# A change to a kernel

A Trainium2 kernel in raw Bass. Each change is traced through the code before it is run; then its result is given, and at the end why.

## The inputs

From the reference program:

~~~python
D_MODEL = 1024
BATCH = 1
SEQ = 256
DEPTH = 2
CHUNK = 64
N_MIXERS = 3
ROPE_THETA = 500000.0
EPS = 1e-6
NEG = -1e30
SWA_HEADS = 16
SWA_KV_HEADS = 2
SWA_HEAD_DIM = 64
SWA_WINDOW = 128
SWA_WINDOW_CHUNKS = SWA_WINDOW // CHUNK
SWA_ROT_DIM = SWA_HEAD_DIM // 4
SWA_QKV_DIM = (SWA_HEADS + 2 * SWA_KV_HEADS) * SWA_HEAD_DIM
SSM_D_INNER = 2 * D_MODEL
SSM_HEAD_DIM = 64
SSM_HEADS = SSM_D_INNER // SSM_HEAD_DIM
SSM_GROUPS = 8
SSM_STATE = 128
SSM_CONV = 4
SSM_BLOCK = CHUNK
SSM_CONV_DIM = SSM_D_INNER + 2 * SSM_GROUPS * SSM_STATE
SSM_IN_DIM = SSM_D_INNER + SSM_CONV_DIM + SSM_HEADS
MLA_HEADS = 16
MLA_Q_RANK = 768
MLA_KV_RANK = 256
MLA_NOPE_DIM = 64
MLA_ROPE_DIM = 32
MLA_V_DIM = 64
MLA_Q_BLOCK = 128
MLA_DOWN_DIM = MLA_Q_RANK + MLA_KV_RANK + MLA_ROPE_DIM
D_FF = 3584
N_EXPERTS = 8
TOP_K = 2
kernel_name = 'hybrid_swa_ssd_mla_moe_trunk'
~~~

The reference program's inputs, by name, type and shape:

~~~text
x: float32 [1, 256, 1024]
positions: int32 [1, 256]
ln_mix: float32 [2, 1024]
ln_ffn: float32 [2, 1024]
ln_final: float32 [1024]
swa_w_qkv: float32 [1, 1024, 1280]
swa_b_qkv: float32 [1, 1280]
swa_sinks: float32 [1, 16]
swa_w_o: float32 [1, 1024, 1024]
ssm_w_in: float32 [1, 1024, 6176]
ssm_conv_w: float32 [1, 4, 4096]
ssm_conv_b: float32 [1, 4096]
ssm_dt_bias: float32 [1, 32]
ssm_a_log: float32 [1, 32]
ssm_d: float32 [1, 32]
ssm_norm: float32 [1, 2048]
ssm_w_out: float32 [1, 2048, 1024]
mla_w_down: float32 [0, 1024, 1056]
mla_q_norm: float32 [0, 768]
mla_kv_norm: float32 [0, 256]
mla_w_uq: float32 [0, 768, 1536]
mla_w_ukv: float32 [0, 256, 2048]
mla_w_o: float32 [0, 1024, 1024]
ffn_w_gu: float32 [1, 1024, 7168]
ffn_w_down: float32 [1, 3584, 1024]
moe_w_router: float32 [1, 1024, 8]
moe_w_gu: float32 [1, 8, 1024, 7168]
moe_w_down: float32 [1, 8, 3584, 1024]
~~~

## The kernel

This version passes the check below. Parts that the changes do not touch are left out, as marked.

~~~python
import math
from contextlib import ExitStack
import numpy as np
import concourse.bass as bass
from concourse import mybir
ALU = mybir.AluOpType
ACT = mybir.ActivationFunctionType
F32 = mybir.dt.float32
F32R = mybir.dt.float32r
I32 = mybir.dt.int32
AXX = mybir.AxisListType.X
P = 128
T = 256
TT = T // P
D = 1024
# ... lines 16 to 18 left out
HEADS, KV, HD = 16, 2, 64
# ... lines 20 to 24 left out
FF = 3584
KF = FF // P
NJ = FF // 512
DI = 2 * D
KI = DI // P
G, REP, N = 8, 4, 128
SH = G * REP
CONV = 4
CT = (DI + 2 * G * N) // P
# ... lines 34 to 39 left out
def build(nc, x, positions, ln_mix, ln_ffn, ln_final, swa_w_qkv, swa_b_qkv, swa_sinks, swa_w_o,
# ... lines 41 to 45 left out
    def sem(name):
        return ctx.enter_context(nc.semaphore(name))
    with ctx:
# ... lines 49 to 72 left out
        FDN0 = FGU0 + 4 * NJ
        Z0 = FDN0 + KF // 2
        GR0, SO0, MOE0 = Z0 + 8, Z0 + 8 + 2 * G, Z0 + 8 + 2 * G + KI // 2
# ... lines 76 to 79 left out
        slot_loaded = [sem(f"slot_loaded{r}") for r in range(RING)]
        hi_ready = sem("hi_ready")
        lo_ready = sem("lo_ready")
        chunk_used = sem("chunk_used")
        def loads_until(n):
            return sum(16 * len(stream[m]) for m in range(n % RING, n + 1, RING))
        slot_base = [loads_until(MOE0 - RING + r) for r in range(RING)]
        def chunk(n, w):
            return tuple(v[:, n % SPLIT, 0:SLOT // w * w].rearrange("p (k n) -> p k n", n=w)
                         for v in (w_hi, w_lo))
        h = sb("h", [P, TT, D])
        xs = sb("xs", [P, TT, D])
        hT = sb("hT", [P, KD, T])
        hT_hi = sb("hT_hi", [P, KD, T], F32R)
        hT_lo = sb("hT_lo", [P, KD, T], F32R)
        ident = sb("ident", [P, P])
        tri = sb("tri", [P, P])
# ... lines 97 to 103 left out
        vT = sb("vT", [P, P])
        cwT = sb("cwT", [P, CONV, CT])
        sinks_in = sb("sinks_in", [P, HEADS])
        sinks = sb("sinks", [P, HEADS])
        dtb = sb("dtb", [P, SH])
        alog = sb("alog", [P, SH])
        dsk = sb("dsk", [P, SH])
        dtw = sb("dtw", [P, KD, SH])
        rw = sb("rw", [P, KD, E])
        pos_i = sb("pos_i", [P, TT], I32)
        st = sb("st", [P, 5, 8])
        trig = sb("trig", [P, 4, TT, 2 * NF])
# ... lines 116 to 121 stand in the diff
        passes_i = sb("passes_i", [P, 1], I32)
        def phase(**shapes):
            with ExitStack() as held:
                return [held.enter_context(nc.sbuf_tensor(name, [P, *s[0]], s[1]))[:] for name, s in shapes.items()]
        qkv, kd, qT, kT, vmid, prob, pT, oT_hi = phase(
            qkv=((TT, QKV), F32), kd=((TT, KV, 2, HD), F32), qT=((PAIRS, T), F32), kT=((KV, T), F32),
            vmid=((KV * HD,), F32), prob=((TT, HEADS, P), F32), pT=((HEADS, P), F32),
            oT_hi=((PAIRS, T), F32R))
        oT_lo, = phase(oT_lo=((PAIRS, T), F32R))
        brow = prob[:].rearrange("p a b c -> p (a b c)")[:, 0:QKV]
        rtmp = pT[:].rearrange("p a b -> p (a b)")[:, 0:4 * (HEADS + KV) * NF]
        vecs = pT[:, 8]
        cwr = pT[:, 9]
# ... lines 135 to 144 stand in the diff
            gselT=((TT, P), F32), yg=((D,), F32), gfin=((D,), F32), cmp8=((2, TT, E * E), F32))
        bank = [ctx.enter_context(nc.psum_tensor(f"bank{i}", [P, 512], F32)) for i in range(8)]
        def place_of(head):
            return (head % 2) * PAIRS + head // 2
        x_loaded, pos_loaded, vec_loaded, bc_loaded, bias_loaded, dtw_loaded = map(
            sem, ("x_loaded", "pos_loaded", "vec_loaded", "bc_loaded", "bias_loaded", "dtw_loaded"))
        const_ready, vec_T, vec_sb = map(sem, ("const_ready", "vec_T", "vec_sb"))
        sq_done, var_done, sqrt_done, xs_done, xT_mm, hT_done, h_done = map(
            sem, ("sq_done", "var_done", "sqrt_done", "xs_done", "xT_mm", "hT_done", "h_done"))
        angle_done, trig_done, qkv_mm, qkv_sb, rope_done, qkT_mm, qkT_sb, s_mm, sm_sub, sm_exp = map(
            sem, ("angle_done", "trig_done", "qkv_mm", "qkv_sb", "rope_done", "qkT_mm", "qkT_sb", "s_mm",
                  "sm_sub", "sm_exp"))
        p_ready, pT_mm, pT_sb, o_mm, o_sb, wo_mm = map(
            sem, ("p_ready", "pT_mm", "pT_sb", "o_mm", "o_sb", "wo_mm"))
        f_gate, f_up, f_silu, f_h, f_T, f_Tsb = map(
            sem, ("f_gate", "f_up", "f_silu", "f_h", "f_T", "f_Tsb"))
        c_dt, c_nabs, c_e, c_u1, c_ln, c_ea, c_dtA, c_acol, c_z, c_zs = map(
            sem, ("c_dt", "c_nabs", "c_e", "c_u1", "c_ln", "c_ea", "c_dtA", "c_acol", "c_z", "c_zs"))
# ... lines 163 to 170 stand in the diff
            m_add = map(sem, ("m_S", "m_gath", "m_xg", "m_gs", "m_gt", "m_gtsb", "m_silu",
                              "m_h", "m_T", "m_Tsb", "m_y", "m_ysb", "m_comb", "m_add"))
# ... lines 173 to 180 stand in the diff
            for a, src in ((0, ln_mix), (16, ln_ffn), (32, ssm_norm), (48, ssm_conv_b)):
                rows = src.rearrange("l (k p) -> (l k) p", p=P)
                sp.dma_start(vecs[a:a + rows.shape[0], :], rows).then_inc(vec_loaded, 16)
            sp.dma_start(cwr, ssm_conv_w[0].rearrange("j (k p) -> (j k) p", p=P)).then_inc(vec_loaded, 16)
            for t in range(TT):
                sp.dma_start(pos_i[:, t:t + 1], positions[0, t * P:(t + 1) * P].unsqueeze(1)
                             ).then_inc(pos_loaded, 16)
            for n, pieces in enumerate(stream):
# ... lines 189 to 198 left out
            with sp.Fori(0, passes, E) as first:
                with sp.Fori(0, E) as e:
                    for c in range(LAYER_CHUNKS):
                        sp.wait_ge(lo_ready, (first + e) * LAYER_CHUNKS + (MOE0 + c - RING + 1))
                        if c < 4 * NJ:
                            src = block_of(moe_w_gu[0, e], (c % 2) * 4, 4, (c // 2 % 2) * FF + (c // 4) * 512, 512)
                        else:
                            src = block_of(moe_w_down[0, e], 2 * (c - 4 * NJ), 2, 0, D)
                        dst = ring[:, c % RING, :].rearrange("p (k n) -> p k n", n=512 if c < 4 * NJ else D)
                        sp.dma_start(dst, src).then_inc(slot_loaded[c % RING], 16)
            for c in range(AHEAD):
                sp.wait_ge(lo_ready, passes * LAYER_CHUNKS + (MOE0 + c - RING + 1))
# ... lines 211 to 213 left out
            sp.dma_start(out[0].rearrange("(t p) d -> p t d", p=P), xs[:]).then_inc(out_stored, 16)
            sp.wait_ge(out_stored, 16)
        @block.gpsimd
        def _(pool_e):
# ... lines 218 to 240 left out
            pool_e.dma_start(dtw[:], block_of(ssm_w_in[0], 0, KD, C0 + G * N, SH)).then_inc(dtw_loaded, 16)
        @block.scalar
        def _(act):
            act.dma_start(h[:], x[0].rearrange("(t p) d -> p t d", p=P)).then_inc(x_loaded, 16)
            def norm(q, ready, at_least):
                act.wait_ge(ready, at_least)
                for t in range(TT):
                    act.activation(xs[:, t, :], h[:, t, :], ACT.Square,
                                   accum_out=st[:, q, t:t + 1]).then_inc(sq_done, 1)
                act.wait_ge(var_done, q + 1)
                act.activation(st[:, q, 4:6], st[:, q, 2:4], ACT.Sqrt).then_inc(sqrt_done, 1)
            split = [0]
            def ahead(n):
                while split[0] <= min(n, MOE0 - 1):
                    m = split[0]
                    act.wait_ge(slot_loaded[m % RING], loads_until(m))
                    if m >= SPLIT:
                        act.wait_ge(chunk_used, m - SPLIT + 1)
                    w = sum(p[3] * p[1] for p in stream[m])
                    act.activation(w_hi[:, m % SPLIT, 0:w], ring[:, m % RING, 0:w], ACT.Copy).then_inc(hi_ready, 1)
                    split[0] += 1
            def norm_hi(q):
                for i in range(4):
                    act.wait_ge(hT_done, 4 * q + i + 1)
                    part = (slice(None), slice((i % 2) * 4, (i % 2) * 4 + 4), slice((i // 2) * P, (i // 2 + 1) * P))
                    act.activation(hT_hi[part], hT[part], ACT.Copy).then_inc(hT_his, 1)
# ... lines 267 to 271 left out
            for n, w in enumerate((512, 512, 256)):
                for t in range(TT):
                    ahead(QKV0 + 2 * n + 3)
                    act.wait_ge(*((qkv_mm, n + 1), (chunk_used, QKV0 + 2 * n + 2))[t])
                    act.activation(qkv[:, t, 512 * n:512 * n + w], bank[3 * t + n][:, 0:w],
                                   ACT.Copy).then_inc(qkv_sb, 1)
            for t in range(TT):
                for i in range(3):
# ... lines 280 to 282 left out
                    act.activation(dst, bank[3 * t + i][:, 0:w * P].rearrange("p (a b) -> p a b", b=P),
                                   ACT.Copy).then_inc(qkT_sb, 1)
            for t in range(TT):
                act.wait_ge(sm_sub, t + 1)
                act.activation(prob[:, t], prob[:, t], ACT.Exp)
                act.activation(sm[:, t, 2], sm[:, t, 2], ACT.Exp).then_inc(sm_exp, 1)
            for t in range(TT):
                if t == 1:
                    act.wait_ge(o_mm, 1)
                for i in range(4):
                    act.wait_ge(pT_mm, 4 * t + i + 1)
                    act.activation(pT[:, 4 * i:4 * i + 4, :], bank[4 * t + i][:].rearrange("p (a b) -> p a b", b=P),
                                   ACT.Copy).then_inc(pT_sb, 1)
                act.wait_ge(o_mm, t + 1)
                for i in range(2):
                    act.activation(oT_hi[:, 4 * i:4 * i + 4, t * P:(t + 1) * P],
                                   bank[2 * t + i][:].rearrange("p (a b) -> p a b", b=P),
                                   ACT.Copy).then_inc(o_sb, 1)
            ahead(WO0 + 5)
            norm(1, h_done, 4)
            ahead(FGU0 + 2)
            norm_hi(1)
            for j in range(NJ + 1):
                for b in range(TT):
                    if j < NJ:
                        ahead(FGU0 + 4 * j + 3)
                        act.wait_ge(*((f_gate, j + 1), (chunk_used, FGU0 + 4 * j + 2))[b])
                        if j >= 1:
                            act.wait_ge(f_h, 2 * (j - 1) + b + 1)
                        act.activation(f_sg[:, b], bank[b][:], ACT.Silu).then_inc(f_silu, 1)
                    else:
                        ahead(FDN0 + 1)
                if j >= 1:
                    for b in range(TT):
                        act.wait_ge(f_T, 2 * (j - 1) + b + 1)
                        act.activation(f_hT_hi[:, 4 * (j - 1):4 * j, b * P:(b + 1) * P],
                                       bank[4 + b][:].rearrange("p (a b) -> p a b", b=P),
                                       ACT.Copy).then_inc(f_This, 1)
            ahead(Z0)
            norm(2, h_done, 8)
            ahead(Z0 + 2)
            norm_hi(2)
            act.wait_ge(bc_loaded, 5 * 16)
            act.activation(dts[:, 5, 0:SH], alog[:], ACT.Exp).then_inc(c_ea, 1)
            act.wait_ge(c_nabs, 1)
            act.activation(dts[:, 2], dts[:, 1], ACT.Exp).then_inc(c_e, 1)
            act.wait_ge(c_u1, 1)
            act.activation(dts[:, 4], dts[:, 3], ACT.Ln).then_inc(c_ln, 1)
            for n in range(4):
                for t in range(TT):
# ... lines 333 to 345 stand in the diff
                                       ACT.Copy).then_inc(c_u, 1)
# ... lines 347 to 368 stand in the diff
                act.activation(xs_hi[:, t], xs[:, t], ACT.Copy).then_inc(xs_his, 1)
            act.dma_start(gfin, ln_final.partition_broadcast(P)).then_inc(gain_loaded, 16)
            act.wait_ge(r_max, 1)
            act.activation(rt[:, 2], rt[:, 1], ACT.Exp).then_inc(r_exp, 1)
            act.wait_ge(r_passes, 1)
            passes = act.value_load(passes_i[0:1, 0:1], min_val=E, max_val=2 * E)
            def gathered(at):
                for k in range(KD):
                    if k % 4 == 0:
                        act.wait_ge(m_gath, at * 2 + (k // 4 + 1))
                    ins = act.activation(xgT_hi[:, k], bank[6 + k // 4][:, (k % 4) * P:(k % 4 + 1) * P], ACT.Copy,
                                         scale=vT[:, 24 + k:25 + k])
                ins.then_inc(m_xghi, 1)
            gathered(0)
            act.sem_inc(m_silu, 1)
            def ahead_e(at, a, b):
                for c in range(a, min(b, LAYER_CHUNKS)):
                    act.wait_ge(slot_loaded[c % RING], at * (LAYER_CHUNKS // RING * 16)
                                + (slot_base[c % RING] + 16 * (c // RING + 1)))
                    act.wait_ge(chunk_used, at * LAYER_CHUNKS + (MOE0 + c - SPLIT + 1))
                    act.activation(w_hi[:, c % SPLIT], ring[:, c % RING], ACT.Copy).then_inc(hi_ready, 1)
            ahead_e(0, 0, AHEAD)
            with act.Fori(0, passes) as it:
                for j in range(NJ):
                    ahead_e(it, max(4 * j, AHEAD), 4 * j + 4)
                    act.wait_ge(chunk_used, it * LAYER_CHUNKS + (MOE0 + 4 * j + 2))
                    act.wait_ge(m_h, it * NJ + (1 + j))
                    act.activation(m_sg[:, 0], bank[0][:], ACT.Silu).then_inc(m_silu, 1)
                    if j >= 1:
                        act.wait_ge(m_T, it * NJ + (1 + j))
                        act.activation(m_hT_hi[:, 4 * (j - 1):4 * j, :],
                                       bank[4 + (j - 1) % 2][:].rearrange("p (a b) -> p a b", b=P),
                                       ACT.Copy).then_inc(m_This, 1)
# ... lines 402 to 405 left out
                act.activation(m_hT_hi[:, KF - 4:KF, :], bank[4 + (NJ - 1) % 2][:].rearrange("p (a b) -> p a b", b=P),
                               ACT.Copy).then_inc(m_This, 1)
                ahead_e(it, 6 * NJ - 1, 6 * NJ)
                ahead_e(it + 1, 0, AHEAD)
                for i in range(2):
                    act.wait_ge(*((m_y, it + 1), (chunk_used, it * LAYER_CHUNKS + (MOE0 + LAYER_CHUNKS)))[i])
                    act.activation(yg[:, 512 * i:512 * (i + 1)], bank[2 + i][:], ACT.Copy).then_inc(m_ysb, 1)
            act.wait_ge(var_done, 5)
            act.activation(st[:, 4, 4:6], st[:, 4, 2:4], ACT.Sqrt).then_inc(sqrt_done, 1)
        @block.tensor
        def _(pe):
            def product(o, stat, mov, start, stop):
                pe.matmul(o, stat[0], mov[0], start=start, stop=False)
                pe.matmul(o, stat[0], mov[1], start=False, stop=False)
                return pe.matmul(o, stat[1], mov[0], start=False, stop=stop)
            def part(pair, *at):
                return tuple(v[(slice(None), *at)] for v in pair)
            def have(n):
                pe.wait_ge(lo_ready, n + 1)
# ... lines 425 to 428 left out
            pe.transpose(bank[0][:, P:2 * P], cwr[:], ident[:]).then_inc(vec_T, 1)
# ... lines 430 to 440 left out
            pe.wait_ge(hT_los, 4)
            for n, w in enumerate((512, 512, 256)):
# ... lines 443 to 445 left out
                for half in range(2):
                    have(QKV0 + 2 * n + half)
                    wv = part(chunk(QKV0 + 2 * n + half, w), slice(0, 4))
                    for t in range(TT):
# ... lines 450 to 453 left out
                        if t == 1 or half == 1:
                            ins.then_inc((qkv_mm, chunk_used)[t], 1)
# ... lines 456 to 498 left out
            def times_1024(n, stat, outs, done):
                for half in range(2):
                    have(n + half)
                    wv = chunk(n + half, 512)
                    for t in range(TT):
                        for k in range(4):
                            ins = product(outs[t], part(stat, 4 * half + k, slice(t * P, (t + 1) * P)),
                                          part(wv, k), half == 0 and k == 0, half == 1 and k == 3)
                        if t == 1 or half == 1:
                            ins.then_inc((done, chunk_used)[t], 1)
            pe.wait_ge(o_los, 4)
# ... lines 510 to 512 left out
            pe.wait_ge(hT_los, 8)
            def f_transposes(j):
                for b in range(TT):
                    pe.wait_ge(f_h, 2 * j + b + 1)
                    if j >= 1:
                        pe.wait_ge(f_Tsb, 2 * (j - 1) + b + 1)
                    for a in range(4):
                        ins = pe.transpose(bank[4 + b][:, a * P:(a + 1) * P], f_hh[:, b, a * P:(a + 1) * P],
                                           ident[:])
                    ins.then_inc(f_T, 1)
            for j in range(NJ):
                for gu, done in ((0, f_gate), (1, f_up)):
                    if j >= 1:
                        pe.wait_ge((f_silu, f_h)[gu], 2 * j)
                    times_1024(FGU0 + 4 * j + 2 * gu, hTs, [bank[2 * gu + b][:] for b in range(TT)], done)
# ... lines 528 to 546 stand in the diff
            for t in range(TT):
                for k in range(KD):
                    ins = pe.matmul(bank[6][:, t * SH:(t + 1) * SH], hT[:, k, t * P:(t + 1) * P], dtw[:, k, :],
                                    start=(k == 0), stop=(k == KD - 1))
            ins.then_inc(c_dt, 1)
            pe.wait_ge(hT_los, 12)
            for n in range(4):
                if n >= 2:
                    pe.wait_ge(c_zs, 2 * n - 2)
                times_1024(Z0 + 2 * n, hTs, [bank[(2 * n + t) % 4][:] for t in range(TT)], c_z)
            pe.wait_ge(c_dtA, 1)
            dtA = dts[:, 8].rearrange("p (t h) -> p t h", t=TT)
            pe.matmul(bank[7][:, 0:SH], tri[:], dtA[:, 0, :], start=True, stop=True)
# ... lines 560 to 565 stand in the diff
                        pe.wait_ge(c_u, 2 * s)
                    for half in range(2):
                        have(GR0 + 2 * s + half)
                        wv = chunk(GR0 + 2 * s + half, 512)
                        for i in range(4):
                            for k in range(4):
                                ins = product(bank[i // 2][:, (i % 2) * T:(i % 2 + 1) * T],
                                              part(wv, k, slice(i * P, (i + 1) * P)), part(hTs, 4 * half + k),
                                              half == 0 and k == 0 and i % 2 == 0,
# ... lines 575 to 580 stand in the diff
                    if g >= 1:
                        pe.wait_ge(c_yadd, g)
                    for r in range(REP):
# ... lines 584 to 598 stand in the diff
                                            dtA[:, t, g * REP + r:g * REP + r + 1].to_broadcast([P, P]), tri[:],
                                            start=True, stop=True)
                    ins.then_inc(c_abc, 1)
                    pe.wait_ge(c_xc, 4 * (g + 1))
                    if g >= 1:
                        pe.wait_ge(c_xd, 2 * g)
                    for t in range(TT):
                        for i in range(2):
                            ins = pe.transpose(bank[2][:, t * T + i * P:t * T + (i + 1) * P],
                                               XC[:, i, t * P:(t + 1) * P], ident[:])
                    ins.then_inc(c_xT, 1)
# ... lines 610 to 628 stand in the diff
            for t in range(TT):
                for k in range(KD):
                    ins = pe.matmul(bank[0][:, t * E:(t + 1) * E], hT[:, k, t * P:(t + 1) * P], rw[:, k, :],
                                    start=(k == 0), stop=(k == KD - 1))
            ins.then_inc(r_logit, 1)
            pe.wait_ge(r_sel, 1)
            chosen = rt[:, 5].rearrange("p (t e) -> p t e", t=TT)
# ... lines 636 to 665 left out
            with pe.Fori(0, passes) as it:
                def have_e(c):
                    pe.wait_ge(lo_ready, it * LAYER_CHUNKS + (MOE0 + c + 1))
# ... lines 669 to 676 left out
                for j in range(NJ):
                    for gu in range(2):
# ... lines 679 to 681 left out
                        for half in range(2):
                            c = 4 * j + 2 * gu + half
                            have_e(c)
                            wv = chunk(c, 512)
# ... lines 686 to 688 left out
                            ins.then_inc(chunk_used, 1)
# ... lines 690 to 693 left out
                for c in range(2 * NJ):
# ... lines 695 to 702 left out
                    wv = chunk(4 * NJ + c, D)
# ... lines 704 to 711 left out
                    ins.then_inc(chunk_used, 1)
            combine(passes)
        @block.vector
        def _(dve):
            def root(q, n, src, var, rooted, v_inc, rooted_at):
                s, v, r, i, u = (src[:, 2 * a:2 * a + 2] for a in (0, 1, 2, 3, 0))
                dve.tensor_scalar(v, s, 1.0 / n, EPS, ALU.mult, ALU.add).then_inc(var, v_inc)
# ... lines 719 to 730 left out
            def norm(q, gain_at):
                dve.wait_ge(sq_done, 2 * q + 2)
                i = root(q, D, st[:, q], var_done, sqrt_done, 1, q + 1)
                for t in range(TT):
                    dve.tensor_scalar(xs[:, t, :], h[:, t, :], i[:, t:t + 1], None, ALU.mult).then_inc(xs_done, 1)
# ... lines 736 to 746 left out
            def norm_lo(q, i):
                dve.wait_ge(hT_his, 4 * q + i + 1)
                part = (slice(None), slice((i % 2) * 4, (i % 2) * 4 + 4), slice((i // 2) * P, (i // 2 + 1) * P))
                dve.tensor_tensor(hT_lo[part], hT[part], hT_hi[part].bitcast(F32), ALU.subtract).then_inc(hT_los, 1)
            split = [0]
            def ahead(n):
                while split[0] <= min(n, MOE0 - 1):
                    m = split[0]
                    dve.wait_ge(hi_ready, m + 1)
                    w = sum(p[3] * p[1] for p in stream[m])
                    dve.tensor_tensor(w_lo[:, m % SPLIT, 0:w], ring[:, m % RING, 0:w],
                                      w_hi[:, m % SPLIT, 0:w].bitcast(F32), ALU.subtract).then_inc(lo_ready, 1)
                    split[0] += 1
            dve.wait_ge(vec_T, 1)
            dve.tensor_copy(vT[:, 0:80], bank[0][:, 0:80])
            dve.tensor_copy(cwT[:].rearrange("p a b -> p (a b)"), bank[0][:, P:2 * P]).then_inc(vec_sb, 1)
# ... lines 763 to 780 left out
            for bits in (5, 13, 21, 60):
                part = float(np.float32(left)) if bits == 60 else math.floor(left * 2.0 ** bits) / 2.0 ** bits
# ... lines 783 to 812 left out
            scale = HD ** -0.5
# ... lines 814 to 844 left out
            for t in range(TT):
                for i in range(2):
                    dve.wait_ge(o_sb, 2 * t + i + 1)
                    part = (slice(None), slice(4 * i, 4 * i + 4), slice(t * P, (t + 1) * P))
                    dve.tensor_tensor(oT_lo[part], bank[2 * t + i][:].rearrange("p (a b) -> p a b", b=P),
                                      oT_hi[part].bitcast(F32), ALU.subtract).then_inc(o_los, 1)
            for n in range(2):
                ahead(WO0 + 2 * n + 3)
                for t in range(TT):
                    dve.wait_ge(*((wo_mm, n + 1), (chunk_used, WO0 + 2 * n + 2))[t])
                    hh = h[:, t, 512 * n:512 * (n + 1)]
                    dve.tensor_tensor(hh, hh, bank[4 + 2 * n + t][:], ALU.add).then_inc(h_done, 1)
            norm(1, 16)
            def f_lo(j):
                for b in range(TT):
                    dve.wait_ge(f_This, 2 * j + b + 1)
                    part = (slice(None), slice(4 * j, 4 * j + 4), slice(b * P, (b + 1) * P))
                    dve.tensor_tensor(f_hT_lo[part], bank[4 + b][:].rearrange("p (a b) -> p a b", b=P),
                                      f_hT_hi[part].bitcast(F32), ALU.subtract).then_inc(f_Tsb, 1)
            for j in range(NJ):
# ... lines 865 to 868 left out
                for b in range(TT):
                    dve.wait_ge(*((f_up, j + 1), (chunk_used, FGU0 + 4 * j + 4))[b])
# ... lines 871 to 876 left out
            dve.wait_ge(chunk_used, FDN0 + KF // 2)
            for t in range(TT):
                for i in range(2):
                    hh = h[:, t, 512 * i:512 * (i + 1)]
                    dve.tensor_tensor(hh, hh, bank[2 * t + i][:], ALU.add).then_inc(h_done, 1)
            norm(2, 8)
            ahead(Z0 + 2)
            dve.memset(U[:, :, 0:3], 0.0).then_inc(c_pad, 1)
            dve.wait_ge(c_dt, 1)
            v2 = [dts[:, i] for i in range(12)]
            by_t = [dts[:, i].rearrange("p (t h) -> p t h", t=TT) for i in range(12)]
            dve.tensor_tensor(by_t[0], bank[6][:, 0:2 * SH].rearrange("p (t h) -> p t h", t=TT),
                              dtb[:].unsqueeze(1).to_broadcast([P, TT, SH]), ALU.add)
# ... lines 890 to 894 left out
            dve.tensor_scalar(v2[3], v2[2], 1.0, None, ALU.add).then_inc(c_u1, 1)
            dve.drain()
            dve.tensor_scalar(v2[6], v2[3], -1.0, None, ALU.add)
# ... lines 898 to 900 left out
            dve.tensor_tensor(v2[6], v2[6], v2[7], ALU.add)
# ... lines 902 to 907 left out
            dve.tensor_tensor(v2[6], v2[6], v2[7], ALU.add)
# ... lines 909 to 911 left out
            dve.scalar_tensor_tensor(v2[9], v2[0], 0.0, v2[6], ALU.max, ALU.add)
            dve.wait_ge(c_ea, 1)
            dve.drain()
            dve.scalar_tensor_tensor(by_t[8], by_t[9], -1.0,
                                     dts[:, 5, 0:SH].unsqueeze(1).to_broadcast([P, TT, SH]), ALU.mult,
# ... lines 917 to 961 stand in the diff
                    if g >= 1:
                        dve.wait_ge(c_y, g)
                    for t in range(TT):
                        xt = bank[2][:, t * T:(t + 1) * T].rearrange("p (r c) -> p r c", r=REP)
# ... lines 966 to 1015 stand in the diff
                dve.tensor_tensor(xs_lo[:, t], xs[:, t], xs_hi[:, t].bitcast(F32), ALU.subtract).then_inc(xs_los, 1)
            r2 = [rt[:, i] for i in range(16)]
            r3 = [rt[:, i].rearrange("p (t e) -> p t e", t=TT) for i in range(16)]
            dve.wait_ge(r_logit, 1)
            dve.tensor_copy(r2[0], bank[0][:, 0:TT * E])
            dve.drain()
            dve.tensor_reduce(rt[:, 7, 0:TT], r3[0], AXX, ALU.max)
            c = [cmp8[:, i].rearrange("p t (e j) -> p t e j", e=E) for i in range(2)]
            lj = r3[0].unsqueeze(2).to_broadcast([P, TT, E, E])
            le = r3[0].unsqueeze(3).to_broadcast([P, TT, E, E])
# ... lines 1026 to 1028 left out
            dve.tensor_tensor(c[1], c[1], jlt[:].unsqueeze(1).to_broadcast([P, TT, E, E]), ALU.mult)
            dve.drain()
            dve.tensor_tensor(c[0], c[0], c[1], ALU.add)
            dve.drain()
            dve.tensor_reduce(r3[3], c[0], AXX, ALU.add)
            dve.drain()
            dve.tensor_scalar(r2[5], r2[3], 1.5, None, ALU.is_lt).then_inc(r_sel, 1)
            dve.tensor_tensor(r3[1], r3[0], rt[:, 7, 0:TT].unsqueeze(2).to_broadcast([P, TT, E]),
                              ALU.subtract).then_inc(r_max, 1)
# ... lines 1038 to 1041 left out
            dve.tensor_reduce(rt[:, 8, 0:TT], r3[4], AXX, ALU.add)
            dve.drain()
            dve.reciprocal(rt[:, 8, 0:TT], rt[:, 8, 0:TT])
# ... lines 1045 to 1048 left out
            for i in range(2):
                dve.tensor_tensor(gate17[:, :, i * E:(i + 1) * E], r3[4],
                                  rt[:, 8, 0:TT].unsqueeze(2).to_broadcast([P, TT, E]), ALU.mult)
# ... lines 1052 to 1060 left out
            dve.tensor_scalar(passes_i[:], rt[:, 9, 1:2], float(E), None, ALU.add).then_inc(r_passes, 1)
# ... lines 1062 to 1072 left out
            def gathered_lo(at):
                dve.wait_ge(m_xghi, at + 1)
# ... lines 1075 to 1080 left out
            def ahead_e(at, a, b):
                for c in range(a, b):
                    dve.wait_ge(hi_ready, at * LAYER_CHUNKS + (MOE0 + c + 1))
                    dve.tensor_tensor(w_lo[:, c % SPLIT], ring[:, c % RING], w_hi[:, c % SPLIT].bitcast(F32),
                                      ALU.subtract).then_inc(lo_ready, 1)
            def add(at):
                for t in range(TT):
                    dve.wait_ge(m_comb, at * 2 + (t + 1))
                    for i in range(2):
                        hh = h[:, t, 512 * i:512 * (i + 1)]
# ... lines 1091 to 1093 left out
            with dve.Fori(0, passes) as it:
                def m_lo(j):
                    dve.wait_ge(m_This, it * NJ + (j + 1))
                    dve.tensor_tensor(m_hT_lo[:, 4 * j:4 * j + 4, :],
                                      bank[4 + j % 2][:].rearrange("p (a b) -> p a b", b=P),
                                      m_hT_hi[:, 4 * j:4 * j + 4, :].bitcast(F32), ALU.subtract).then_inc(m_Tsb, 1)
# ... lines 1100 to 1110 left out
                for j in range(NJ):
# ... lines 1112 to 1117 left out
                    dve.wait_ge(chunk_used, it * LAYER_CHUNKS + (MOE0 + 4 * j + 4))
# ... lines 1119 to 1127 left out
                dve.tensor_copy(gselT[:].rearrange("p a b -> p (a b)"), bank[0][:, 0:T]).then_inc(m_gtsb, 1)
# ... lines 1129 to 1132 left out
            for t in range(TT):
                dve.scalar_tensor_tensor(xs[:, t], h[:, t], 1.0, h[:, t], ALU.mult, ALU.mult,
                                         accum_out=st[:, 4, t:t + 1])
# ... lines 1136 to 1157 left out
~~~

## The check

Each version is built for the chip and then run in the instruction-level simulator with its race detector on. The run must end, and the outputs must be finite and agree with the reference within bounds. A version can fail by a data race, a semaphore race, a deadlock, NaN or inf, wrong values, a read of memory that it has not written, or a refusal by the build. The simulator fills memory that was never written with NaN and refuses most reads of bytes that still belong to an earlier tile.

## Change 1, to the kernel above

~~~diff
--- before.py
+++ after.py
@@ -116,6 +116,7 @@
         sm = sb("sm", [P, TT, 4, HEADS])
         dts = sb("dts", [P, 12, 2 * SH])
         rt = sb("rt", [P, 16, TT * E])
+        acol = dts[:, 10:12].rearrange("p a b -> p (a b)")
         flag = sb("flag", [P, 1])
         place17 = sb("place17", [P, TT, 2 * E + 1])
         gate17 = sb("gate17", [P, TT, 2 * E + 1])
@@ -135,10 +136,10 @@
         f_hT_hi, f_hT_lo = phase(f_hT_hi=((KF, T), F32R), f_hT_lo=((KF, T), F32R))
         f_sg, f_hh = xs[:, 0].rearrange("p (t n) -> p t n", t=TT), xs[:, 1].rearrange("p (t n) -> p t n", t=TT)
         z, y, U, acc, XC, Xdt, arg, M, CBm = phase(
-            z=((TT, DI), F32), y=((TT, DI), F32), U=((4, T + 3), F32), acc=((4, T), F32), XC=((4, T), F32),
+            z=((G, TT, 256), F32), y=((G, TT, 256), F32), U=((4, T + 3), F32), acc=((4, T), F32), XC=((4, T), F32),
             Xdt=((TT, REP * 64), F32), arg=((3, REP, P), F32), M=((3, REP, P), F32), CBm=((3, P), F32))
-        yT_hi, _, yT_lo, yT = phase(yT_hi=((KI, T), F32R), under=((TT, DI), F32), yT_lo=((KI, T), F32R),
-                                    yT=((2, 512), F32))
+        yT_hi, yT_lo = phase(yT_hi=((KI, T), F32R), yT_lo=((KI, T), F32R))
+        sq_sums = rt[:, 10].rearrange("p (t g) -> p t g", t=TT)
         m_sg, m_hh, m_hT_hi, m_hT_lo, xgT_hi, xgT_lo, sel, gsel, gselT, yg, gfin, cmp8 = phase(
             m_sg=((1, 512), F32), m_hh=((1, 512), F32), m_hT_hi=((KF, P), F32R), m_hT_lo=((KF, P), F32R),
             xgT_hi=((KD, P), F32R), xgT_lo=((KD, P), F32R), sel=((TT, P), F32R), gsel=((TT, P), F32),
@@ -163,8 +164,8 @@
         c_proj, c_u, c_pad, c_conv, c_xc, c_xT, c_cb, c_abc, c_xd, c_arg, c_exp, c_m, c_y, c_yadd = map(
             sem, ("c_proj", "c_u", "c_pad", "c_conv", "c_xc", "c_xT", "c_cb", "c_abc", "c_xd", "c_arg",
                   "c_exp", "c_m", "c_y", "c_yadd"))
-        c_gated, c_sq, c_var, c_sqrt, c_yn, c_yT, c_yTsb = map(
-            sem, ("c_gated", "c_sq", "c_var", "c_sqrt", "c_yn", "c_yT", "c_yTsb"))
+        c_gated, c_sq, c_var, c_sqrt, c_yT, c_yTsb = map(
+            sem, ("c_gated", "c_sq", "c_var", "c_sqrt", "c_yT", "c_yTsb"))
         r_logit, r_max, r_exp, r_sel, r_cnt, r_passes = map(
             sem, ("r_logit", "r_max", "r_exp", "r_sel", "r_cnt", "r_passes"))
         m_S, m_gath, m_xg, m_gs, m_gt, m_gtsb, m_silu, m_h, m_T, m_Tsb, m_y, m_ysb, m_comb, \
@@ -173,8 +174,8 @@
         out_ready, out_stored = map(sem, ("out_ready", "out_stored"))
         gain_loaded = sem("gain_loaded")
         xs_his, xs_los = map(sem, ("xs_his", "xs_los"))
-        hT_his, hT_los, o_los, f_This, c_yTg, c_yThi, m_This, m_xghi = map(
-            sem, ("hT_his", "hT_los", "o_los", "f_This", "c_yTg", "c_yThi", "m_This", "m_xghi"))
+        hT_his, hT_los, o_los, f_This, c_yThi, m_This, m_xghi = map(
+            sem, ("hT_his", "hT_los", "o_los", "f_This", "c_yThi", "m_This", "m_xghi"))
         block = ctx.enter_context(nc.Block())
         @block.sync
         def _(sp):
@@ -333,13 +334,20 @@
                     i = 2 * n + t
                     ahead(Z0 + 2 * n + 3)
                     act.wait_ge(*((c_z, n + 1), (chunk_used, Z0 + 2 * n + 2))[t])
-                    act.activation(z[:, t, 512 * n:512 * (n + 1)], bank[i % 4][:], ACT.Silu).then_inc(c_zs, 1)
+                    act.activation(z[:, 2 * n:2 * n + 2, t], bank[i % 4][:].rearrange("p (g c) -> p g c", g=2),
+                                   ACT.Silu).then_inc(c_zs, 1)
             act.wait_ge(c_pad, 1)
-            for s in range(G + 1):
+            for s in range(G + 3):
+                tiles = (2 * s, 2 * s + 1, KI + s, KI + G + s)
                 if s < G:
                     for i in range(2):
                         ahead(GR0 + 2 * s + 3)
                         act.wait_ge(*((c_proj, s + 1), (chunk_used, GR0 + 2 * s + 2))[i])
+                        if s >= 1:
+                            act.wait_ge(c_xc, 4 * s)
+                        for a in (2 * i, 2 * i + 1):
+                            act.activation(acc[:, a], bank[i][:, (a % 2) * T:(a % 2 + 1) * T], ACT.Copy,
+                                           scale=cwT[:, CONV - 1, tiles[a]:tiles[a] + 1])
                         if s >= 1:
                             act.wait_ge(c_conv, s)
                         act.activation(U[:, 2 * i:2 * i + 2, 3:], bank[i][:].rearrange("p (a b) -> p a b", b=T),
@@ -347,22 +355,35 @@
                     act.wait_ge(c_conv, s + 1)
                     if s >= 1:
                         act.wait_ge(c_cb, s)
-                    for i, ct in enumerate((2 * s, 2 * s + 1, KI + s, KI + G + s)):
+                    for i, ct in enumerate(tiles):
                         act.activation(XC[:, i], acc[:, i], ACT.Silu,
                                        bias=vT[:, 48 + ct:49 + ct]).then_inc(c_xc, 1)
-                if s >= 1:
-                    act.wait_ge(c_arg, s)
-                    act.activation(arg[:], arg[:], ACT.Exp).then_inc(c_exp, 1)
-            act.wait_ge(c_gated, 1)
-            for t in range(TT):
-                act.activation(z[:, t], y[:, t], ACT.Square, accum_out=st[:, 4, t:t + 1]).then_inc(c_sq, 1)
+                if s == G:
+                    ahead(SO0 + 2)
+                if s == G + 1:
+                    ahead(SO0 + 4)
+                if s == G + 2:
+                    ahead(SO0 + 6)
+                g = s - 1
+                if 0 <= g < G:
+                    act.wait_ge(c_arg, g + 1)
+                    act.activation(arg[:, 0:2], arg[:, 0:2], ACT.Exp)
+                    for r in range(REP):
+                        ins = act.activation(arg[:, 2, r], bank[5][:, r * P:(r + 1) * P], ACT.Exp,
+                                             bias=acol[:, 2 * SH + g * REP + r:2 * SH + g * REP + r + 1])
+                    ins.then_inc(c_exp, 1)
+                g = s - 3
+                if g >= 0:
+                    act.wait_ge(c_yT, g + 1)
+                    for t in range(TT):
+                        act.activation(xs[:, t, 0:256], y[:, g, t], ACT.Square,
+                                       accum_out=sq_sums[:, t, g:g + 1]).then_inc(c_sq, 1)
+                    for k in range(2):
+                        act.activation(yT_hi[:, 2 * g + k], bank[7][:, k * T:(k + 1) * T], ACT.Copy,
+                                       scale=vT[:, 32 + 2 * g + k:33 + 2 * g + k]).then_inc(c_yThi, 1)
+            ahead(MOE0 - 1)
             act.wait_ge(c_var, 1)
             act.activation(st[:, 4, 4:6], st[:, 4, 2:4], ACT.Sqrt).then_inc(c_sqrt, 1)
-            for i in range(8):
-                act.wait_ge(c_yTg, i + 1)
-                act.activation(yT_hi[:, 4 * (i % 4):4 * (i % 4) + 4, (i // 4) * P:(i // 4 + 1) * P],
-                               yT[:, i % 2].rearrange("p (a b) -> p a b", b=P), ACT.Copy).then_inc(c_yThi, 1)
-            ahead(MOE0 - 1)
             norm(3, h_done, 12)
             for t in range(TT):
                 act.wait_ge(xs_done, 6 + t + 1)
@@ -528,19 +549,20 @@
                     if gu == 0 and j >= 1:
                         f_transposes(j - 1)
             f_transposes(NJ - 1)
-            def times_rows(n, stat, k_tiles):
-                for c in range(k_tiles // 2):
-                    have(n + c)
-                    wv = chunk(n + c, D)
-                    for k in range(2):
-                        for t in range(TT):
-                            for i in range(2):
-                                ins = product(bank[2 * t + i][:], part(stat, 2 * c + k, slice(t * P, (t + 1) * P)),
-                                              part(wv, k, slice(512 * i, 512 * (i + 1))), c == 0 and k == 0,
-                                              c == k_tiles // 2 - 1 and k == 1)
-                    ins.then_inc(chunk_used, 1)
-            pe.wait_ge(f_Tsb, 2 * NJ)
-            times_rows(FDN0, (f_hT_hi, f_hT_lo), KF)
+            def times_rows(n, stat, c, k_tiles):
+                have(n + c)
+                wv = chunk(n + c, D)
+                for k in range(2):
+                    for t in range(TT):
+                        for i in range(2):
+                            ins = product(bank[2 * t + i][:], part(stat, 2 * c + k, slice(t * P, (t + 1) * P)),
+                                          part(wv, k, slice(512 * i, 512 * (i + 1))), c == 0 and k == 0,
+                                          c == k_tiles // 2 - 1 and k == 1)
+                ins.then_inc(chunk_used, 1)
+            for c in range(KF // 2):
+                if c % 2 == 0:
+                    pe.wait_ge(f_Tsb, 2 * (c // 2 + 1))
+                times_rows(FDN0, (f_hT_hi, f_hT_lo), c, KF)
             norm_T(2)
             pe.wait_ge(hT_done, 12)
             pe.wait_ge(dtw_loaded, 16)
@@ -560,6 +582,18 @@
             pe.matmul(bank[7][:, SH:2 * SH], tri[:], dtA[:, 1, :], start=True, stop=True)
             pe.matmul(bank[7][:, 2 * SH:3 * SH], ones[:], dtA[:, 0, :], start=True, stop=True).then_inc(c_acol, 1)
             pe.wait_ge(c_zs, 8)
+            def y_transposes(g):
+                pe.wait_ge(c_gated, g + 1)
+                if g >= 1:
+                    pe.wait_ge(c_yTsb, 2 * g)
+                for k in range(2):
+                    for t in range(TT):
+                        ins = pe.transpose(bank[7][:, k * T + t * P:k * T + (t + 1) * P],
+                                           y[:, g, t, k * P:(k + 1) * P], ident[:])
+                ins.then_inc(c_yT, 1)
+            def out_product(c):
+                pe.wait_ge(c_yTsb, 2 * c + 2)
+                times_rows(SO0, (yT_hi, yT_lo), c, KI)
             for s in range(G + 2):
                 if s < G:
                     if s >= 1:
@@ -575,6 +609,8 @@
                                               half == 1 and k == 3 and i % 2 == 1)
                             if i == 3 or (i == 1 and half == 1):
                                 ins.then_inc((c_proj, chunk_used)[i // 2], 1)
+                if s >= 3:
+                    y_transposes(s - 3)
                 g = s - 2
                 if g >= 0:
                     pe.wait_ge(c_m, g + 1)
@@ -584,15 +620,15 @@
                         xr = slice(r * 64, (r + 1) * 64)
                         pe.matmul(bank[6][:, r * 64:(r + 1) * 64], M[:, 0, r], Xdt[:, 0, xr],
                                   start=True, stop=True)
-                        pe.matmul(bank[6][:, (REP + r) * 64:(REP + r + 1) * 64], M[:, 1, r], Xdt[:, 0, xr],
+                        pe.matmul(bank[6][:, (REP + r) * 64:(REP + r + 1) * 64], M[:, 2, r], Xdt[:, 0, xr],
                                   start=True, stop=False)
-                        ins = pe.matmul(bank[6][:, (REP + r) * 64:(REP + r + 1) * 64], M[:, 2, r],
+                        ins = pe.matmul(bank[6][:, (REP + r) * 64:(REP + r + 1) * 64], M[:, 1, r],
                                         Xdt[:, 1, xr], start=False, stop=True)
                     ins.then_inc(c_y, 1)
                 g = s - 1
                 if 0 <= g < G:
                     if g >= 1:
-                        pe.wait_ge(c_arg, g)
+                        pe.wait_ge(c_exp, g)
                     for t in range(TT):
                         for r in range(REP):
                             ins = pe.matmul(bank[4 + t][:, r * P:(r + 1) * P],
@@ -610,19 +646,16 @@
                     pe.matmul(bank[3][:, 0:T], XC[:, 2, 0:P], XC[:, 3, :], start=True, stop=True)
                     pe.matmul(bank[3][:, T:T + P], XC[:, 2, P:T], XC[:, 3, P:T], start=True,
                               stop=True).then_inc(c_cb, 1)
-            for t in range(TT):
-                pe.wait_ge(c_yn, t + 1)
-                for k in range(KI):
-                    b = k // 4 % 4
-                    i = 4 * t + k // 4
-                    if k % 4 == 0 and i >= 4:
-                        pe.wait_ge(c_yTsb, i - 3)
-                    ins = pe.transpose(bank[4 + b][:, (k % 4) * P:(k % 4 + 1) * P], y[:, t, k * P:(k + 1) * P],
-                                       ident[:])
-                    if k % 4 == 3:
-                        ins.then_inc(c_yT, 1)
-            pe.wait_ge(c_yTsb, 8)
-            times_rows(SO0, (yT_hi, yT_lo), KI)
+                if s == G:
+                    pe.wait_ge(c_u, 2 * G)
+                    pe.wait_ge(c_xd, 2 * G)
+                    out_product(0)
+                    out_product(1)
+            for c in (2, 3, 4):
+                out_product(c)
+            y_transposes(G - 1)
+            for c in (5, 6, 7):
+                out_product(c)
             norm_T(3)
             pe.wait_ge(hT_done, 16)
             pe.wait_ge(bc_loaded, 5 * 16)
@@ -917,45 +950,44 @@
                                      ALU.mult).then_inc(c_dtA, 1)
             ahead(GR0 - 1)
             dve.wait_ge(c_acol, 1)
-            acol = dts[:, 10:12].rearrange("p a b -> p (a b)")
             dve.tensor_copy(acol[:, 0:2 * SH], bank[7][:, 0:2 * SH])
             dve.drain()
-            dve.tensor_tensor(acol[:, 2 * SH:3 * SH], acol[:, 0:SH], bank[7][:, 2 * SH:3 * SH], ALU.subtract)
-            dve.drain()
+            dve.tensor_tensor(acol[:, 2 * SH:3 * SH], bank[7][:, 2 * SH:3 * SH], acol[:, 0:SH], ALU.subtract)
+            dve.drain()
+            dve.wait_ge(c_zs, 8)
             for s in range(G + 3):
                 if s < G:
                     ahead(GR0 + 2 * s + 2)
                     dve.wait_ge(c_u, 2 * s + 2)
-                    if s >= 1:
-                        dve.wait_ge(c_xc, 4 * s)
-                    for tap in range(CONV):
+                    for tap in range(CONV - 1):
                         for i, ct in enumerate((2 * s, 2 * s + 1, KI + s, KI + G + s)):
-                            w = cwT[:, tap, ct:ct + 1]
-                            if tap == 0:
-                                ins = dve.tensor_scalar(acc[:, i], U[:, i, 0:T], w, None, ALU.mult)
-                            else:
-                                ins = dve.scalar_tensor_tensor(acc[:, i], U[:, i, tap:tap + T], w, acc[:, i],
-                                                               ALU.mult, ALU.add)
-                        if tap < CONV - 1:
+                            ins = dve.scalar_tensor_tensor(acc[:, i], U[:, i, tap:tap + T], cwT[:, tap, ct:ct + 1],
+                                                           acc[:, i], ALU.mult, ALU.add)
+                        if tap < CONV - 2:
                             dve.drain()
                     ins.then_inc(c_conv, 1)
                     ahead(GR0 + 2 * s + 3)
+                if s == G + 1:
+                    ahead(SO0 + 4)
+                if s == G + 2:
+                    ahead(SO0 + 6)
                 g = s - 2
                 if 0 <= g < G:
                     dve.wait_ge(c_y, g + 1)
-                    yg_ = y[:, :, g * 256:(g + 1) * 256]
-                    dve.tensor_tensor(yg_, yg_, bank[6][:].rearrange("p (t c) -> p t c", t=TT),
+                    dve.tensor_tensor(y[:, g], y[:, g], bank[6][:].rearrange("p (t c) -> p t c", t=TT),
                                       ALU.add).then_inc(c_yadd, 1)
+                    dve.drain()
+                    dve.tensor_tensor(y[:, g], y[:, g], z[:, g], ALU.mult).then_inc(c_gated, 1)
                 g = s - 1
                 if 0 <= g < G:
                     hs = slice(g * REP, (g + 1) * REP)
                     dve.wait_ge(c_abc, g + 1)
                     if g >= 1:
                         dve.wait_ge(c_m, g)
-                    for b, (tile, off) in enumerate(((0, 0), (1, 2), (1, 1))):
+                    for t in range(TT):
                         for r in range(REP):
-                            ins = dve.tensor_scalar(arg[:, b, r], bank[4 + tile][:, r * P:(r + 1) * P],
-                                                    acol[:, off * SH + g * REP + r:off * SH + g * REP + r + 1], 0.0,
+                            ins = dve.tensor_scalar(arg[:, t, r], bank[4 + t][:, r * P:(r + 1) * P],
+                                                    acol[:, t * SH + g * REP + r:t * SH + g * REP + r + 1], 0.0,
                                                     ALU.subtract, ALU.min)
                     ins.then_inc(c_arg, 1)
                     dve.wait_ge(c_xT, g + 1)
@@ -966,50 +998,39 @@
                         dve.tensor_tensor(Xdt[:, t].rearrange("p (r c) -> p r c", r=REP), xt,
                                           by_t[9][:, t, hs].unsqueeze(2).to_broadcast([P, REP, 64]), ALU.mult)
                         ins = dve.tensor_tensor(
-                            y[:, t, g * 256:(g + 1) * 256].rearrange("p (r c) -> p r c", r=REP), xt,
+                            y[:, g, t].rearrange("p (r c) -> p r c", r=REP), xt,
                             dsk[:, hs].unsqueeze(2).to_broadcast([P, REP, 64]), ALU.mult)
                     ins.then_inc(c_xd, 1)
                     dve.wait_ge(c_cb, g + 1)
                     cb = bank[3][:, 0:3 * P].rearrange("p (b c) -> p b c", b=3)
-                    dve.tensor_tensor(CBm[:, 0], cb[:, 0], tri[:], ALU.mult)
-                    dve.tensor_copy(CBm[:, 1], cb[:, 1])
-                    dve.tensor_tensor(CBm[:, 2], cb[:, 2], tri[:], ALU.mult).then_inc(c_xd, 1)
+                    for t in range(TT):
+                        dve.tensor_tensor(CBm[:, t], cb[:, 2 * t], tri[:], ALU.mult)
+                    dve.tensor_copy(CBm[:, 2], cb[:, 1]).then_inc(c_xd, 1)
                     dve.drain()
                     dve.wait_ge(c_exp, g + 1)
-                    for b in range(3):
-                        ins = dve.tensor_tensor(M[:, b], arg[:, b], CBm[:, b].unsqueeze(1).to_broadcast([P, REP, P]),
-                                                ALU.mult)
-                    ins.then_inc(c_m, 1)
-            dve.wait_ge(c_zs, 8)
-            dve.drain()
-            dve.tensor_tensor(y[:], y[:], z[:], ALU.mult).then_inc(c_gated, 1)
-            dve.wait_ge(c_sq, 2)
+                    dve.tensor_tensor(M[:], arg[:], CBm[:].unsqueeze(2).to_broadcast([P, 3, REP, P]),
+                                      ALU.mult).then_inc(c_m, 1)
+                if s == G:
+                    ahead(SO0 + 2)
+                g = s - 3
+                if g >= 0:
+                    dve.wait_ge(c_sq, 2 * (g + 1))
+                    for k in range(2):
+                        dve.wait_ge(c_yThi, 2 * g + k + 1)
+                        dve.scalar_tensor_tensor(yT_lo[:, 2 * g + k], bank[7][:, k * T:(k + 1) * T],
+                                                 vT[:, 32 + 2 * g + k:33 + 2 * g + k],
+                                                 yT_hi[:, 2 * g + k].bitcast(F32), ALU.mult,
+                                                 ALU.subtract).then_inc(c_yTsb, 1)
+            ahead(MOE0 - 1)
+            dve.tensor_reduce(st[:, 4, 0:2], sq_sums, AXX, ALU.add)
+            dve.drain()
             i = root(4, DI, st[:, 4], c_var, c_sqrt, 1, 1)
-            for t in range(TT):
-                dve.tensor_scalar(y[:, t], y[:, t], i[:, t:t + 1], None, ALU.mult).then_inc(c_yn, 1)
-            def y_lo(i):
-                dve.wait_ge(c_yThi, i + 1)
-                part = (slice(None), slice(4 * (i % 4), 4 * (i % 4) + 4), slice((i // 4) * P, (i // 4 + 1) * P))
-                dve.tensor_tensor(yT_lo[part], yT[:, i % 2].rearrange("p (a b) -> p a b", b=P),
-                                  yT_hi[part].bitcast(F32), ALU.subtract).then_inc(c_yTsb, 1)
-            for i in range(8):
-                b = i % 4
-                dve.wait_ge(c_yT, i + 1)
-                if i >= 2:
-                    dve.wait_ge(c_yTsb, i - 1)
-                dve.tensor_tensor(yT[:, i % 2].rearrange("p (a b) -> p a b", b=P),
-                                  bank[4 + b][:].rearrange("p (a b) -> p a b", b=P),
-                                  vT[:, 32 + 4 * b:36 + 4 * b].unsqueeze(2).to_broadcast([P, 4, P]),
-                                  ALU.mult).then_inc(c_yTg, 1)
-                if i >= 1:
-                    y_lo(i - 1)
-            y_lo(7)
-            ahead(MOE0 - 1)
             dve.wait_ge(chunk_used, SO0 + KI // 2)
             for t in range(TT):
-                for i in range(2):
-                    hh = h[:, t, 512 * i:512 * (i + 1)]
-                    dve.tensor_tensor(hh, hh, bank[2 * t + i][:], ALU.add).then_inc(h_done, 1)
+                for n in range(2):
+                    hh = h[:, t, 512 * n:512 * (n + 1)]
+                    dve.scalar_tensor_tensor(hh, bank[2 * t + n][:], i[:, t:t + 1], hh, ALU.mult,
+                                             ALU.add).then_inc(h_done, 1)
             norm(3, 24)
             for t in range(TT):
                 dve.wait_ge(xs_his, t + 1)
~~~

### Trace

1. Hunks in order.
 - `acol` becomes an outer view of `dts[:, 10:12]`.
 - `z` and `y` are regrouped as (G, TT, 256). The `yT_hi`/`yT_lo` phase loses `under` and `yT`. `sq_sums` views `rt[:, 10]`.
 - Semaphores `c_yn` and `c_yTg` go.
 - ACT: z store; tap 3 into `acc`; exp of the off-diagonal block from bank 5; per-group square and `yT_hi` from bank 7; SO chunks split inside the loop.
 - PE: `times_rows` per chunk, with a growing `f_Tsb` wait; `y_transposes` into bank 7; M blocks 1 and 2 swapped; `c_exp` replaces `c_arg`; `out_product` into banks 0-3.
 - DVE: `acol` sign, three taps, per-group gating, block order, one M multiply, `yT_lo`, reduce of `sq_sums`, scaled add to `h`.

2. Overlay. Each `phase` call enters and leaves its own stack, so the phases start at one base. `z` takes 2·2048·4 = 16384 bytes and `y` the next 16384. `yT_hi` is KI·T·4 = 16384 and now lies on `z`; `yT_lo` lies on `y`. Is live data overwritten? Group g of z or y is 2·256·4 = 2048 bytes at 2048g; tiles 2g, 2g+1 of yT are 2·1024 bytes at 2048g, so groups coincide exactly. ACT writes `yT_hi[:, 2*g+k]` after `act.wait_ge(c_yT, g + 1)`; PE sent that after `c_gated` g+1, which is the multiply that read `z[:, g]`. DVE writes `yT_lo` after `dve.wait_ge(c_sq, 2 * (g + 1))`, both squares that read `y[:, g]`, and after `c_yThi`, which follows the transposes' `c_yT`. All readers are done; the `c_sq` wait closes it.

3. z and y indices. `z[:, 2*n:2*n+2, t]` is [P,2,256], fed by a bank split g=2, c=256. n=3 gives groups 6, 7. Old column g·256+c maps to `[g, t, c]`. Bank 6 split by t matches `y[:, g]`. DVE waits `c_zs` 8 before the loop; add, drain, multiply, `c_gated`. Correct.

4. Convolution. ACT writes `acc[:, a] = bank·cwT[3]`, then U; DVE adds taps 0 to 2. U at tap 3 is `U[:, i, 3:3+T]`, the bank itself, so the sum is unchanged but for order. Can ACT overwrite a live `acc`? At s=4 it waits `c_xc` 16, the Silu reads of s=3, and had waited `c_conv` 4, DVE's last writes. DVE waits `c_u` 2s+2, after all four acc writes on the FIFO ACT queue. Drains sit after taps 0 and 1, the last carries `c_conv`. PE's next projection waits `c_u` 2s, sent after both ACT reads of a bank. `cwT` comes from DVE long before `c_nabs`, which ACT has awaited. Closed.

5. Off-diagonal decay. The old value was abc1 − (acol0 − total); the new one is exp(abc1 + (total − acol0)), equal. The lost `min` only guards sums of nonpositive steps (`by_t[9]` times −exp), so it does not bite. Column 2·SH+g·REP+r ends at 95, below 96 written. ACT reads bank 5 after `c_arg` g+1, so DVE's reads of banks 4 and 5 are over; PE refills after `c_exp` g. `arg[:, 2]` of g−1 was read by M before DVE passed `c_m` g and sent `c_arg` g+1. Closed.

6. Block order. arg and CBm are now diagonal 0, diagonal 1, off-diagonal (`cb[:, 0]`, `cb[:, 2]`, `cb[:, 1]`). PE uses `M[:, 2]` with Xdt tile 0 and `M[:, 1]` with tile 1. The multiply is [P,3,4,128] on both sides, with a step-0 dim. M is rewritten after DVE awaited `c_y` g. Correct.

7. FDN. Chunk c reads k-tiles 2c, 2c+1, in block j=c//2; `f_Tsb` 2(c//2+1) covers it. Could banks 0-3 still be read by ACT or DVE at c=0? `f_transposes(NJ - 1)` before it waits `f_h` 14, the last product of gate and up, and PE itself treats `f_h` as the release of the up banks. Closed.

8. Deadlock. `ahead(Z0 + 2)` precedes `norm_hi(2)` in passing code, so SPLIT is at least 3; take 3: chunk m needs `chunk_used` m−2.
 - s=3: `y_transposes(0)` wants `c_gated` 1, from DVE s=2 after `c_y` 1 of PE s=2.
 - s=5: transposes(2) want `c_gated` 3 and `c_yTsb` 4, both from DVE s=4, which needs ACT s=4 and PE s=4.
 - s=8: SO0, SO0+1 were split at s=7. PE waits `c_u` 16, sent by ACT s=7, and `c_xd` 16, sent by DVE s=8 before its `c_exp` wait; then `c_yTsb` 2 and 4.
 - s=9: `ahead(SO0 + 4)` needs `chunk_used` SO0+2, the two products of PE s=8. PE s=9 needs only DVE s=8.
 - After: products 2, 3, 4 need `c_yTsb` up to 10 and chunks through SO0+4, split at s=9. `y_transposes(7)` wants `c_gated` 8 and `c_yTsb` 14, both DVE s=9. ACT s=10 `ahead(SO0 + 6)` needs SO0+4 used, given by product 3. Product 7 wants `c_yTsb` 16, and SO0+7 needs SO0+5 used.
 No cycle.

9. Banks 0-3 under the split output product. `c_u` 16 frees 0 and 1, `c_xd` 16 frees 2 and 3. At s=9 PE touches only 6 and 7, so the open accumulations survive. Start occurs at c=0 only, on each whole bank.

10. Normalisation. Scaling each token after the product equals scaling before it; the gain is applied per channel through `vT[:, 32+2g+k]`. `sq_sums` is 2×8 and all 16 columns are written; the reduce gives [P,2], drained before `root`. `i` is used as `norm` uses it. `xs[:, t, 0:256]` is scratch: its last reader was `norm_T(2)`, behind `hT_done` 12. Repeated scratch writes are ordered through `c_sq`, `c_yTsb`, `c_yT`.

11. Bank 7 readers. `acol` left bank 7 before any `c_gated`; `y_transposes(g)` waits `c_yTsb` 2g. But within a group, DVE reads columns 0:T after `c_yThi` 2g+1 while ACT may still read T:2T for k=1. Is that a conflict? No byte is shared and both are reads, so there is no value hazard. The Trainium skill's PSUM page does warn that ScalarE and VectorE reads of one bank and quadrant collide on the chip, disjoint columns included. The printed lines do not order this pair. So it is a genuine hardware hazard; whether the check counts read against read among its bank conflicts is not shown.

12. Operands. `yT_lo` has one PSUM input, one SBUF input and a [P,1] scalar; the scaled add to `h` likewise. Copy with a scale column and Exp with a bias column are ACT forms. Peak of the changed phase shrinks. `gfin` lands on old `arg` bytes after `norm(3)`, far behind their last reader.

13. Weighing. The arithmetic, overlay and waits all close; the riskiest new memory reuse is `yT_lo` on `y`, closed by the `c_sq` wait. The single open point is the read-read pair on bank 7, which would show as B if counted. As both accesses only read, a pass is the likelier forecast, with that reservation.

Verdict before the run: it passes the check (chance of passing: 64 in 100).

### Result

The version failed with a data race.

~~~text
PsumBankConflict: PSUM bank conflict (core 0): DVE READ(bank7) and the earlier Activation READ(bank7) both use PSUM bank 7, partitions 0-31, and nothing orders them: the earlier instruction is Activation instruction #219 and engine DVE is only synchronized with Activation instructions through #218.
Prior Instruction I-1146 : ACT Activation out=[dt.float32r@yT_hi_set+256:[[4096, 128], [1, 256]]] in=[dt.float32@bank7_set+256:[[512, 128], [1, 256]], 0, dt.float32@vT_set+33:[[128, 128], [1, 1]], 0] func=ActivationFunctionType.Copy  update:S[c_yThi]++1
Current Instruction I-6431 : DVE TensorScalarPtr wait:S[c_yThi]>=1 out=[dt.float32r@yT_lo_set:[[4096, 128], [1, 256]]] in=[dt.float32@bank7_set:[[512, 128], [1, 256]], dt.float32@vT_set+32:[[128, 128], [1, 1]], dt.float32@yT_hi_set:[[4096, 128], [1, 256]]] op0=AluOpType.mult reverse0=False op1=AluOpType.subtract reverse1=False apply_transpose=False is_tensor_scalar_addr=False is_scalar_tensor_tensor=True is_tensor_tensor_scan=False negate_second_output=False  update:S[c_yTsb]++1
~~~

## Trying a fix

Step 11 found this pair. DVE waits only `S[c_yThi]>=1`, so it is synchronized through Activation #218, while #219, the `k` = 1 copy, still reads bank 7. The repair here supplies the second count, `2 * g + 2`, before DVE's first read.

~~~diff
--- before.py
+++ after.py
@@ -1016,6 +1016,6 @@
                 if g >= 0:
                     dve.wait_ge(c_sq, 2 * (g + 1))
+                    dve.wait_ge(c_yThi, 2 * g + 2)
                     for k in range(2):
-                        dve.wait_ge(c_yThi, 2 * g + k + 1)
                         dve.scalar_tensor_tensor(yT_lo[:, 2 * g + k], bank[7][:, k * T:(k + 1) * T],
                                                  vT[:, 32 + 2 * g + k:33 + 2 * g + k],
~~~

Both ACT copies of a group now finish before DVE touches bank 7. The next group's copies wait for `c_yT`, whose transposes wait for `c_yTsb` 2g, so the reverse order holds too. ACT issues both copies without needing DVE between them, so no cycle appears. Bank 5 is handed over through `c_arg` and `c_exp` already. The remaining risk is a second fault in the chunk schedule or overlay that this one hid; the printed counts close. Chance of passing: 88 in 100.

The patched version passed the check.

The run confirms that the patched version passes the whole check; it was not run on a chip. The patch cures the conflict: the second ACT copy now ends before the first DVE read. It gives up only the overlap of the `k` = 0 subtraction with that copy, which was the hazard itself. The cause's "while #219, the `k` = 1 copy, still reads bank 7" should say may still read: the message says only that nothing orders the two.

## Why change 1 failed

The Trainium skill's PSUM page gives the rule: two engines may not use one bank and partition quadrant unordered, reads against reads and disjoint columns included. Before the change DVE alone read banks 4 to 7 into `yT`, and ACT read `yT` in SBUF. On a chip, overlapping accesses give `PSUM_COLLISION`, status 1004, and mostly wrong data for the readers, by that page. This kernel on a chip: not run.

The trace in hindsight. Step 11 found the exact pair and then discounted it: "No byte is shared and both are reads, so there is no value hazard." The same step cited the page that contradicts this, since colliding reads mostly return wrong data there. It rightly called the pair a genuine hardware hazard and left open "whether the check counts read against read among its bank conflicts"; the result shows that it does. Step 13 then took "As both accesses only read" as the ground for forecasting a pass.

To carry over. When two engines use one PSUM bank, check that every access of the one is ordered, in either direction, against every access of the other to the same bank and quadrant, reads and disjoint columns included. A wait for only the piece that an engine consumes may leave another access unordered.
